# Gated mix sum shared with GpSimd, order of the first mix evacuation, and PSUM pool for the x1 transposes

A Trainium2 kernel in Tile, reviewed for correctness before it was run.

## The reference

~~~python
import math
import jax, jax.numpy as jnp
from jax import lax
import numpy as np
D_MODEL = 1024
BATCH = 1
SEQ = 256
DEPTH = 1
N_HEADS = 8
HEAD_DIM = 64
ATTN_WIDTH = N_HEADS * HEAD_DIM
MOBA_BLOCK = 256
MOBA_TOPK = 3
Q_CHUNK = 64
ROPE_THETA = 500000.0
ROT_DIM = HEAD_DIM // 4
CONV_GROUPS = 8
CONV_WIDTH = 512
CONV_K = 3
D_FF = 2816
FFN_CONV_K = 3
GATE_WIDTH = 2 * D_MODEL
IN_WIDTH = 3 * ATTN_WIDTH + 3 * CONV_WIDTH + GATE_WIDTH
DEEPNORM_ALPHA = (2.0 * DEPTH) ** 0.25
DEEPNORM_BETA = (8.0 * DEPTH) ** -0.25
LN_EPS = 1e-5
kernel_name = "hybrid_moba_shortconv_convffn_deepnorm"
def layer_norm(x, g, b):
    xf = x.astype(jnp.float32)
    mu = jnp.mean(xf, axis=-1, keepdims=True)
    var = jnp.mean(jnp.square(xf - mu), axis=-1, keepdims=True)
    y = (xf - mu) * lax.rsqrt(var + LN_EPS) * g.astype(jnp.float32) + b.astype(jnp.float32)
    return y.astype(x.dtype)
def causal_dwconv(x, w):
    k = w.shape[0]
    return lax.conv_general_dilated(
        x, w[:, None, :].astype(x.dtype), window_strides=(1,), padding=[(k - 1, 0)],
        dimension_numbers=("NWC", "WIO", "NWC"), feature_group_count=x.shape[-1])
def rope_tables(positions, dtype):
    inv_freq = ROPE_THETA ** (-jnp.arange(0, ROT_DIM, 2, dtype=jnp.float32) / ROT_DIM)
    ang = positions.astype(jnp.float32)[..., None] * inv_freq
    return jnp.cos(ang)[:, :, None, :].astype(dtype), jnp.sin(ang)[:, :, None, :].astype(dtype)
def apply_partial_rope(x, cos, sin):
    xr, xp = x[..., :ROT_DIM], x[..., ROT_DIM:]
    x1, x2 = xr[..., :ROT_DIM // 2], xr[..., ROT_DIM // 2:]
    rot = jnp.concatenate([x1 * cos - x2 * sin, x2 * cos + x1 * sin], axis=-1)
    return jnp.concatenate([rot, xp], axis=-1)
def moba_attention(q, k, v):
    bsz, s, h, dh = q.shape
    nb = -(-s // MOBA_BLOCK)
    s_pad = nb * MOBA_BLOCK
    pad = ((0, 0), (0, s_pad - s), (0, 0), (0, 0))
    k_blk = jnp.pad(k, pad).reshape(bsz, nb, MOBA_BLOCK, h, dh).transpose(0, 3, 1, 2, 4)
    v_blk = jnp.pad(v, pad).reshape(bsz, nb, MOBA_BLOCK, h, dh).transpose(0, 3, 1, 2, 4)
    k_mean = jnp.mean(k_blk.astype(jnp.float32), axis=3)
    topk = min(MOBA_TOPK, nb)
    scale = 1.0 / math.sqrt(dh)
    nqc = s // Q_CHUNK
    q_c = q.reshape(bsz, nqc, Q_CHUNK, h, dh).transpose(0, 1, 3, 2, 4).reshape(bsz * nqc, h, Q_CHUNK, dh)
    b_idx = jnp.repeat(jnp.arange(bsz, dtype=jnp.int32), nqc)
    c_idx = jnp.tile(jnp.arange(nqc, dtype=jnp.int32), bsz)
    head_ix = jnp.arange(h)[:, None, None]
    blk_ids = jnp.arange(nb, dtype=jnp.int32)
    in_blk = jnp.arange(MOBA_BLOCK, dtype=jnp.int32)
    in_chunk = jnp.arange(Q_CHUNK, dtype=jnp.int32)
    def chunk_body(args):
        qc, b, c = args
        kb, vb, km = k_blk[b], v_blk[b], k_mean[b]
        q_pos = c * Q_CHUNK + in_chunk
        own = (c * Q_CHUNK) // MOBA_BLOCK
        s_blk = jnp.einsum("hqd,hnd->hqn", qc.astype(jnp.float32), km)
        s_blk = jnp.where((blk_ids < own)[None, None, :], s_blk, -jnp.inf)
        _, sel = lax.top_k(s_blk, topk)
        valid = sel < own
        k_sel = kb[head_ix, sel]
        v_sel = vb[head_ix, sel]
        s_sel = jnp.einsum("hqd,hqjtd->hqjt", qc, k_sel, preferred_element_type=jnp.float32) * scale
        s_sel = jnp.where(valid[..., None], s_sel, -jnp.inf).reshape(h, Q_CHUNK, topk * MOBA_BLOCK)
        k_own = lax.dynamic_index_in_dim(kb, own, axis=1, keepdims=False)
        v_own = lax.dynamic_index_in_dim(vb, own, axis=1, keepdims=False)
        s_own = jnp.einsum("hqd,htd->hqt", qc, k_own, preferred_element_type=jnp.float32) * scale
        key_pos = own * MOBA_BLOCK + in_blk
        s_own = jnp.where(key_pos[None, None, :] <= q_pos[None, :, None], s_own, -jnp.inf)
        p = jax.nn.softmax(jnp.concatenate([s_sel, s_own], axis=-1), axis=-1).astype(v.dtype)
        p_sel = p[..., :topk * MOBA_BLOCK].reshape(h, Q_CHUNK, topk, MOBA_BLOCK)
        p_own = p[..., topk * MOBA_BLOCK:]
        return (jnp.einsum("hqjt,hqjtd->hqd", p_sel, v_sel)
                + jnp.einsum("hqt,htd->hqd", p_own, v_own))
    o = lax.map(chunk_body, (q_c, b_idx, c_idx))
    return o.reshape(bsz, nqc, h, Q_CHUNK, dh).transpose(0, 1, 3, 2, 4).reshape(bsz, s, h * dh)
def setup_inputs(seed: int = 0) -> dict:
    key = jax.random.key(seed)
    ks = jax.random.split(key, 16)
    f32 = jnp.float32
    nrm = lambda k, shape, s: jax.random.normal(k, shape, f32) * s
    return {
        "x": jax.random.normal(ks[0], (BATCH, SEQ, D_MODEL), f32),
        "positions": jnp.broadcast_to(jnp.arange(SEQ, dtype=jnp.int32), (BATCH, SEQ)),
        "w_in": nrm(ks[1], (DEPTH, D_MODEL, IN_WIDTH), D_MODEL ** -0.5),
        "b_gate": nrm(ks[2], (DEPTH, GATE_WIDTH), 0.1),
        "w_attn_out": nrm(ks[3], (DEPTH, ATTN_WIDTH, D_MODEL), ATTN_WIDTH ** -0.5),
        "conv_w_mix": nrm(ks[4], (DEPTH, CONV_K, CONV_WIDTH), CONV_K ** -0.5),
        "w_conv_out": nrm(ks[5], (DEPTH, CONV_WIDTH, D_MODEL), CONV_WIDTH ** -0.5),
        "w_o": nrm(ks[6], (DEPTH, D_MODEL, D_MODEL), DEEPNORM_BETA * D_MODEL ** -0.5),
        "ln1_g": 1.0 + nrm(ks[7], (DEPTH, D_MODEL), 0.02),
        "ln1_b": nrm(ks[8], (DEPTH, D_MODEL), 0.02),
        "w_up": nrm(ks[9], (DEPTH, D_MODEL, 2 * D_FF), D_MODEL ** -0.5),
        "conv_w_ffn": nrm(ks[10], (DEPTH, FFN_CONV_K, 2 * D_FF), FFN_CONV_K ** -0.5),
        "w_down": nrm(ks[11], (DEPTH, D_FF, D_MODEL), DEEPNORM_BETA * D_FF ** -0.5),
        "ln2_g": 1.0 + nrm(ks[12], (DEPTH, D_MODEL), 0.02),
        "ln2_b": nrm(ks[13], (DEPTH, D_MODEL), 0.02),
    }
def reference(x, positions, w_in, b_gate, w_attn_out, conv_w_mix, w_conv_out, w_o,
              ln1_g, ln1_b, w_up, conv_w_ffn, w_down, ln2_g, ln2_b):
    bsz, s, _ = x.shape
    cos, sin = rope_tables(positions, x.dtype)
    a = ATTN_WIDTH
    c = CONV_WIDTH
    for l in range(DEPTH):
        proj = x @ w_in[l]
        q = proj[..., 0:a].reshape(bsz, s, N_HEADS, HEAD_DIM)
        k = proj[..., a:2 * a].reshape(bsz, s, N_HEADS, HEAD_DIM)
        v = proj[..., 2 * a:3 * a].reshape(bsz, s, N_HEADS, HEAD_DIM)
        off = 3 * a
        gate_b = proj[..., off:off + c]
        gate_c = proj[..., off + c:off + 2 * c]
        h_in = proj[..., off + 2 * c:off + 3 * c]
        gates = jax.nn.sigmoid(proj[..., off + 3 * c:] + b_gate[l])
        g_att, g_cnv = gates[..., :D_MODEL], gates[..., D_MODEL:]
        q = apply_partial_rope(q, cos, sin)
        k = apply_partial_rope(k, cos, sin)
        y_att = moba_attention(q, k, v) @ w_attn_out[l]
        y_cnv = (gate_b * causal_dwconv(gate_c * h_in, conv_w_mix[l])) @ w_conv_out[l]
        mix = (g_att * y_att + g_cnv * y_cnv) @ w_o[l]
        x = layer_norm(DEEPNORM_ALPHA * x + mix, ln1_g[l], ln1_b[l])
        u = causal_dwconv(x @ w_up[l], conv_w_ffn[l])
        f = (jax.nn.silu(u[..., :D_FF]) * u[..., D_FF:]) @ w_down[l]
        x = layer_norm(DEEPNORM_ALPHA * x + f, ln2_g[l], ln2_b[l])
    return x
_drawn_inputs = setup_inputs
def setup_inputs(seed=0):
    import zlib
    import numpy as np
    out = dict(_drawn_inputs(seed))
    spreads = {}
    factors = {'b_gate': 5.188, 'ln1_g': 2.749, 'ln1_b': 2.867, 'ln2_g': 2.891, 'ln2_b': 2.747}
    for name, (base, spread) in spreads.items():
        noise = np.random.default_rng([zlib.crc32(name.encode()), seed]).standard_normal(out[name].shape)
        drawn = base * np.exp(spread * noise) if base else spread * noise
        out[name] = __import__('jax').numpy.asarray(drawn.astype(out[name].dtype))
    for name, factor in factors.items():
        out[name] = (out[name] * factor).astype(out[name].dtype)
    return out
~~~

## The kernel before

This version passed the check below.

~~~python
import math
from contextlib import ExitStack
import concourse.bass as bass
import concourse.tile as tile
from concourse import mybir
from concourse._compat import with_exitstack
F32 = mybir.dt.float32
F32R = mybir.dt.float32r
BF16 = mybir.dt.bfloat16
I32 = mybir.dt.int32
AF = mybir.ActivationFunctionType
ALU = mybir.AluOpType
P = 128
S = 256
D = 1024
KT = D // P
H = 8
HD = 64
AW = 512
CW = 512
DFF = 2816
NP = DFF // P
ALPHA = 2.0 ** 0.25
EPS = 1e-5
SCALE = 1.0 / math.sqrt(HD)
NEG = -1e30
INV_FREQ = [1.0, 0.1939227432012558, 0.03760603070259094, 0.007292664609849453,
            0.0014142135623842478, 0.00027424818836152554, 5.318295734468848e-05,
            1.0313385246263351e-05]
TWO_PI = 6.283185307179586
PI_LO = 3.1415925
MAGIC = 12582912.0
def two_pi_parts(n, bits):
    parts, rest = [], TWO_PI
    for _ in range(n):
        e = math.floor(math.log2(rest))
        q = 2.0 ** (e - bits + 1)
        c = math.floor(rest / q) * q
        parts.append(c)
        rest -= c
    parts.append(rest)
    return parts
CHUNK = 2048
PIECES = {0: (0, 256, 768, 1280, 1792), 1: (0, 768, 1792)}
OFF_B, OFF_C, OFF_H, OFF_G = 3 * AW, 3 * AW + CW, 3 * AW + 2 * CW, 3 * AW + 3 * CW
TAIL = 8
def plan():
    chunks, units, first = [], [], {}
    def chunk(*us):
        c, off = len(chunks), 0
        chunks.append([])
        for k, n, blocks in us:
            chunks[c].append(len(units))
            units.append((c, off, k, n, blocks))
            off += k * n
        assert off <= CHUNK
    def mark(name):
        first[name] = len(units)
    def cols(w, c0):
        chunk(*[(8, P, [(w, 0, 8, c0 + u * P, c0 + (u + 1) * P)]) for u in range(2)])
    def rows(w, k):
        chunk(*[(1, D, [(w, k + u, k + u + 1, 0, D)]) for u in range(2)])
    mark("qkv")
    for k in range(KT):
        chunk((1, S, [("xT", k, k + 1, 0, S)]),
              (2, 512, [("w_in", k, k + 1, 0, 1024)]),
              (1, 512, [("w_in", k, k + 1, 1024, 1536)]))
    for pr in range(2):
        for off in (OFF_H, OFF_C, OFF_B):
            mark((off, pr))
            cols("w_in", off + pr * 256)
    for pr in range(8):
        mark(("g", pr))
        cols("w_in", OFF_G + pr * 256)
    for half in range(2):
        for nm in ("ao", "co"):
            mark((nm, half))
            chunk(*[(4, 256, [(nm, 0, 4, half * 512 + u * 256, half * 512 + u * 256 + 256)]) for u in range(2)])
    mark("wo")
    for k in range(0, 8, 2):
        rows("w_o", k)
    mark("up0")
    for half in range(2):
        chunk(*[(2, 512, [("w_up", k, k + 1, c, c + 256) for k in (4 * half + 2 * u, 4 * half + 2 * u + 1)
                          for c in (0, DFF)]) for u in range(2)])
    for c in range(1, NP // 2):
        mark(("ug", c))
        cols("w_up", c * 256)
        mark(("uv", c))
        cols("w_up", DFF + c * 256)
        d = c - 1
        if 0 <= 2 * d < NP - TAIL:
            mark(("dn", d))
            rows("w_dn", 2 * d)
    for d in range((NP - TAIL) // 2, NP // 2):
        if ("dn", d) not in first:
            mark(("dn", d))
            rows("w_dn", 2 * d)
    return chunks, units, first
def transfers(chunks, units):
    out, at = [], 0
    for c, us in enumerate(chunks):
        end = units[us[-1]][1] + units[us[-1]][2] * units[us[-1]][3]
        cuts = PIECES.get(c, (0, end))
        assert cuts[-1] == end
        out.append([])
        for a, b in zip(cuts, cuts[1:]):
            out[c].append((a, b, at))
            at += P * (b - a)
    return out
@with_exitstack
def layer_kernel(ctx: ExitStack, tc: tile.TileContext, x, wpack, cpack, ln1_g, ln1_b, ln2_g, ln2_b, out):
    nc = tc.nc
    cst = ctx.enter_context(tc.tile_pool(name="cst", bufs=1))
    big = ctx.enter_context(tc.tile_pool(name="big", bufs=1))
    wp = ctx.enter_context(tc.tile_pool(name="wp", bufs=1))
    tmp = ctx.enter_context(tc.tile_pool(name="tmp", bufs=1))
    psum = ctx.enter_context(tc.tile_pool(name="psum", bufs=4, space=bass.MemoryType.PSUM))
    single = ExitStack()
    ps_pool = single.enter_context(tc.tile_pool(name="ps", bufs=4, space=bass.MemoryType.PSUM))
    ctx.enter_context(tc.manual_schedule())
    def acc_bank(name):
        return psum.tile([P, 512], F32, tag="acc", name=name)
    def ps_bank(name):
        return ps_pool.tile([P, 512], F32, tag="ps", name=name)
    def scratch(shape, name, bufs=None, tag="scr"):
        return tmp.tile(shape, F32, tag=tag, name=name, bufs=bufs or 6)
    xr = big.tile([P, 2, D], F32, tag="x", name="xr")
    RAW_BUFS, HL_BUFS = 3, 9
    chunks, plan_units, U = plan()
    blocks = transfers(chunks, plan_units)
    units = [dict(chunk=c, off=off, shape=(k, n), h=None, l=None) for c, off, k, n, _ in plan_units]
    raws = []
    XR_CHUNK = 20
    def issue_dma(c):
        while len(raws) <= c and len(raws) < len(chunks):
            i = len(raws)
            t = wp.tile([P, CHUNK], F32, tag="raw", name=f"raw{i}", bufs=RAW_BUFS)
            raws.append(t)
            for a, b, off in blocks[i]:
                nc.sync.dma_start(t[:, a:b], wpack[off:off + P * (b - a)].rearrange("(p n) -> p n", p=P))
            if i == XR_CHUNK:
                nc.sync.dma_start(xr, x[0].rearrange("(t p) d -> p t d", p=P))
    def alloc(u, part, tag):
        k, n = units[u]["shape"]
        units[u][part] = wp.tile([P, k, n], F32R, tag=tag, name=f"{tag}{u}", bufs=HL_BUFS)
    def split_start(u):
        issue_dma(units[u]["chunk"] + RAW_BUFS - 1)
        alloc(u, "h", "wh")
        alloc(u, "l", "wl")
    def split_h(u):
        issue_dma(units[u]["chunk"] + RAW_BUFS - 1)
        alloc(u, "h", "wh")
        nc.scalar.activation(units[u]["h"], raw_of(u), AF.Copy)
    def split_l(u):
        alloc(u, "l", "wl")
        nc.vector.tensor_tensor(units[u]["l"], raw_of(u), units[u]["h"].bitcast(F32), op=ALU.subtract)
    def raw_of(u):
        un = units[u]
        k, n = un["shape"]
        return raws[un["chunk"]][:, un["off"]:un["off"] + k * n].rearrange("p (k n) -> p k n", k=k)
    def split_part(u, k0, k1, eng=None):
        un = units[u]
        hl_split(un["h"][:, k0:k1], un["l"][:, k0:k1], raw_of(u)[:, k0:k1], eng)
    def split(u, eng=None):
        if u < len(units) and units[u]["h"] is None:
            split_start(u)
            split_part(u, 0, units[u]["shape"][0], eng)
        elif u < len(units) and units[u]["l"] is None:
            split_l(u)
    def low(l, src, h):
        nc.vector.tensor_tensor(l, src, h.bitcast(F32), op=ALU.subtract)
    def hl_split(h, l, src, eng=None):
        nc.scalar.activation(h, src, AF.Copy)
        (eng or nc.vector).tensor_tensor(l, src, h.bitcast(F32), op=ALU.subtract)
    zeros = cst.tile([P, P], BF16, name="zeros")
    nc.vector.memset(zeros, 0.0)
    ident = cst.tile([P, P], F32, name="ident")
    nc.gpsimd.memset(ident, 0.0)
    nc.gpsimd.affine_select(out=ident, in_=ident, compare_op=ALU.not_equal, fill=1.0, base=0,
                            pattern=[[-1, P]], channel_multiplier=1)
    issue_dma(1)
    warm = ps_bank("warm")
    def warm_up(n):
        for i in range(n):
            nc.tensor.matmul(warm[:, 0:P], zeros, zeros, start=True, stop=True)
    warm_up(30)
    mask = cst.tile([P, 384], F32, name="mask")
    nc.gpsimd.memset(mask, 0.0)
    nc.gpsimd.affine_select(out=mask[:, 256:384], in_=mask[:, 256:384], compare_op=ALU.is_ge, fill=NEG, base=0,
                            pattern=[[-1, P]], channel_multiplier=1)
    nc.gpsimd.affine_select(out=mask[:, 0:128], in_=mask[:, 0:128], compare_op=ALU.is_ge, fill=NEG, base=0,
                            pattern=[[-1, P]], channel_multiplier=1)
    MASK = [mask[:, 0:128], mask[:, 128:384]]
    PCOL = [slice(0, 128), slice(128, 384)]
    neghalf = cst.tile([P, 1], F32, name="neghalf")
    nc.gpsimd.memset(neghalf, -0.5)
    neghalf2 = cst.tile([P, 1], F32, name="neghalf2")
    invf = cst.tile([P, 8], F32, name="invf")
    for i, f in enumerate(INV_FREQ):
        nc.gpsimd.memset(invf[:, i:i + 1], f)
    consts = cst.tile([P, 162], F32, name="consts")
    nc.sync.dma_start(consts, cpack)
    posi = consts[:, 160:162].bitcast(I32)
    xT = big.tile([P, KT, 2, S], F32R, tag="xT", name="xT")
    xh, xl = xT[:, :, 0], xT[:, :, 1]
    def w_ffn(tap, j):
        return consts[:, tap * 44 + j:tap * 44 + j + 1]
    def bias_gate(j):
        return consts[:, 132 + j:133 + j]
    def w_mix(tap, j):
        return consts[:, 148 + tap * 4 + j:149 + tap * 4 + j]
    cs = cst.tile([P, 2, 2, 8], F32, name="cs")
    RT = {}
    def rope_tables(part):
        if part == 2:
            nc.scalar.activation(cs, RT["r"], AF.Sin)
            return
        parts = two_pi_parts(6, 4)
        if part == 1:
            n, r = RT["n"], RT["r"]
            for c in parts[1:]:
                nc.vector.scalar_tensor_tensor(r, n, -c, r, op0=ALU.mult, op1=ALU.add)
            nc.vector.tensor_scalar(r[:, 0], r[:, 0], math.pi / 2, None, op0=ALU.add)
            nc.vector.tensor_scalar(r, r, PI_LO, -PI_LO, op0=ALU.min, op1=ALU.max)
            return
        posf = cst.tile([P, 2], F32, name="posf")
        nc.vector.tensor_copy(posf, posi)
        ang = cst.tile([P, 2, 8], F32, name="ang")
        nc.vector.tensor_tensor(ang, posf[:, :, None].to_broadcast([P, 2, 8]),
                                invf[:, None, :].to_broadcast([P, 2, 8]), op=ALU.mult)
        n = RT["n"] = cst.tile([P, 2, 2, 8], F32, name="nrev")
        r = RT["r"] = cst.tile([P, 2, 2, 8], F32, name="rrem")
        for f, ph in ((0, 0.25), (1, 0.0)):
            nc.vector.tensor_scalar(n[:, f], ang, 1.0 / TWO_PI, ph, op0=ALU.mult, op1=ALU.add)
        nc.vector.tensor_scalar(n, n, MAGIC, MAGIC, op0=ALU.add, op1=ALU.subtract)
        for f in range(2):
            nc.vector.scalar_tensor_tensor(r[:, f], n[:, f], -parts[0], ang, op0=ALU.mult, op1=ALU.add)
    def mm3(o, ah, al, bh, bl, start, stop):
        nc.tensor.matmul(o, ah, bh, start=start, stop=False)
        nc.tensor.matmul(o, ah, bl, start=False, stop=False)
        nc.tensor.matmul(o, al, bh, start=False, stop=stop)
    def unit_rows(u, k0, banks, ah, al, first, last, ts=(0, 1)):
        un = units[u]
        nk = un["shape"][0]
        for t in ts:
            for k in range(nk):
                mm3(banks[t], ah[:, k0 + k, t * P:(t + 1) * P], al[:, k0 + k, t * P:(t + 1) * P],
                    un["h"][:, k, :], un["l"][:, k, :], first and k == 0, last and k == nk - 1)
    def cols_wide(u, bank, b, n0=0):
        un = units[u]
        for k in range(un["h"].shape[1]):
            nc.tensor.matmul(bank, un["h"][:, k, n0:n0 + P], b[:, k].rearrange("p a s -> p (a s)"), start=k == 0, stop=False)
    def cols_narrow(u, bank, b, n0=0):
        un = units[u]
        nk = un["l"].shape[1]
        for k in range(nk):
            nc.tensor.matmul(bank[:, 0:S], un["l"][:, k, n0:n0 + P], b[:, k, 0], start=False, stop=k == nk - 1)
    def cols_pair(u, second, banks, b):
        cols_wide(u, banks[-1], b)
        if second:
            cols_narrow(u - 1, banks[0], b)
            cols_narrow(u, banks[1], b)
    LA = 4
    qk = big.tile([P, 2, 2, AW], F32, tag="rows", name="qk")
    qkT = big.tile([P, 2, KT, S], F32R, tag="b16", name="qkT")
    vpt = big.tile([P, 3584], F32R, tag="c16", name="vpt")
    vp = vpt[:, 0:2048].rearrange("p (a t n) -> p a t n", a=2, t=2)
    PT = vpt[:, 2048:3584].rearrange("p (a j n) -> p a j n", a=2, j=2)
    aT = big.tile([P, 4, 2, S], F32R, tag="d8", name="aT")
    yT = big.tile([P, 4, 2, S], F32R, tag="e8", name="yT")
    def rope(t):
        xv = qk[:, t].rearrange("p a (h d) -> p (a h) d", d=HD)[:, :, 0:16].rearrange("p h (i f) -> p h i f", i=2)
        a = scratch([P, 16, 2, 8], f"ra{t}")
        b = scratch([P, 16, 2, 8], f"rb{t}")
        co = cs[:, 0, t][:, None, None, :].to_broadcast([P, 16, 2, 8])
        si = cs[:, 1, t][:, None, None, :].to_broadcast([P, 16, 2, 8])
        nc.vector.tensor_tensor(a, xv, co, op=ALU.mult)
        nc.vector.tensor_tensor(b, xv, si, op=ALU.mult)
        nc.vector.tensor_tensor(xv[:, :, 0, :], a[:, :, 0, :], b[:, :, 1, :], op=ALU.subtract)
        nc.vector.tensor_tensor(xv[:, :, 1, :], a[:, :, 1, :], b[:, :, 0, :], op=ALU.add)
    def qk_transpose(g2):
        b = ps_bank(f"qkt{g2}")
        for gi in range(2):
            g = 2 * g2 + gi
            for t in range(2):
                nc.tensor.transpose(b[:, gi * 256 + t * P:gi * 256 + (t + 1) * P],
                                    qk[:, t, g // 4, (g % 4) * P:(g % 4 + 1) * P], ident)
        QB[g2] = b.rearrange("p (g t) -> p g t", g=2)
    QB = {}
    def qk_h(g2):
        nc.scalar.activation(qkT[:, 0, 2 * g2:2 * g2 + 2, :], QB[g2], AF.Copy)
    def qk_l(g2):
        low(qkT[:, 1, 2 * g2:2 * g2 + 2, :], QB[g2], qkT[:, 0, 2 * g2:2 * g2 + 2, :])
    SB, SM, PR = {}, {}, {}
    def scores(p):
        SB[p] = [ps_bank(f"s{p}_{j}") for j in range(2)]
        for t in range(2):
            n = (t + 1) * P
            for a, b in ((0, 0), (0, 1), (1, 0)):
                for j in range(2):
                    hs = slice(j * HD, (j + 1) * HD)
                    nc.tensor.matmul(SB[p][j][:, t * 256:t * 256 + n], qkT[hs, a, p, t * P:(t + 1) * P],
                                     qkT[hs, b, 4 + p, 0:n], start=a + b == 0, stop=a == 1)
    def masked(p):
        st = tmp.tile([P, 16], F32, tag="st", name=f"st{p}", bufs=4)
        sm = scratch([P, 2, 384], f"sm{p}", tag="pr", bufs=2)
        for t in range(2):
            for j in range(2):
                nc.vector.tensor_tensor_reduce(
                    out=sm[:, j, PCOL[t]], in0=SB[p][j][:, t * 256:t * 256 + P * (t + 1)], in1=MASK[t], scale=SCALE,
                    scalar=-3.0e38, op0=ALU.add, op1=ALU.max, accum_out=st[:, 2 * t + j:2 * t + j + 1])
        nc.vector.tensor_scalar(st[:, 4:8], st[:, 0:4], -1.0, None, op0=ALU.mult)
        SM[p] = (sm, st)
    def exps(p):
        sm, st = SM[p]
        for t in range(2):
            for j in range(2):
                i = 2 * t + j
                nc.scalar.activation(sm[:, j, PCOL[t]], sm[:, j, PCOL[t]], AF.Exp, bias=st[:, 4 + i:5 + i],
                                     accum_out=st[:, 8 + i:9 + i])
        PR[p] = (sm, st)
    def normalize(p):
        pr, st = PR[p]
        nc.vector.reciprocal(st[:, 12:16], st[:, 8:12])
        for t in range(2):
            for j in range(2):
                i = 2 * t + j
                nc.vector.tensor_scalar(pr[:, j, PCOL[t]], pr[:, j, PCOL[t]], st[:, 12 + i:13 + i], None, op0=ALU.mult)
    def probs_T(p):
        pr = PR[p][0]
        for j in range(2):
            b = ps_bank(f"ptp{p}_{j}")
            nc.tensor.transpose(b[:, 0:128], pr[:, j, 256:384], ident)
            nc.tensor.transpose(b[:, 128:256], pr[:, j, 0:128], ident)
            nc.tensor.transpose(b[:, 256:384], pr[:, j, 128:256], ident)
            PR[p, j] = b
    def probs_h(p, j):
        nc.scalar.activation(PT[:, 0, j], PR[p, j][:, 0:384], AF.Copy)
    def probs_l(p, j):
        low(PT[:, 1, j], PR[p, j][:, 0:384], PT[:, 0, j])
    def attend(p):
        b = ps_bank(f"av{p}")
        vs = slice(p * P, (p + 1) * P)
        mm3(b, vp[:, 0, 0, vs], vp[:, 1, 0, vs], PT[:, 0, :, 128:384], PT[:, 1, :, 128:384], True, False)
        late = b.rearrange("p (j q) -> p j q", j=2)[:, :, 128:256]
        mm3(late, vp[:, 0, 1, vs], vp[:, 1, 1, vs], PT[:, 0, :, 0:128], PT[:, 1, :, 0:128], False, True)
        PR[p, "o"] = b
    def attend_h(p):
        for j in range(2):
            hs = slice(j * HD, (j + 1) * HD)
            nc.scalar.activation(aT[hs, p, 0, :], PR[p, "o"][hs, j * 256:(j + 1) * 256], AF.Copy)
    def attend_l(p):
        for j in range(2):
            hs = slice(j * HD, (j + 1) * HD)
            low(aT[hs, p, 1, :], PR[p, "o"][hs, j * 256:(j + 1) * 256], aT[hs, p, 0, :])
    beside = {}
    def at(u, part, f, *a):
        beside.setdefault(u, {}).setdefault(part, []).append((f, a))
    done = {"h": 0, "l": 0}
    SPLIT_LAST = U["up0"]
    def slot(u, products=None):
        if products:
            products()
        mine = beside.pop(u, {})
        for f, a in mine.get("pe", []) + mine.get("act", []):
            f(*a)
        while done["h"] <= min(u + LA + 1, SPLIT_LAST):
            if units[done["h"]]["h"] is None:
                split_h(done["h"])
            done["h"] += 1
        for f, a in mine.get("first", []):
            f(*a)
        while done["l"] <= min(u + LA, SPLIT_LAST):
            if units[done["l"]]["l"] is None:
                split_l(done["l"])
            done["l"] += 1
        for f, a in mine.get("dve", []):
            f(*a)
    def evac_rows(i, banks):
        for t in range(2):
            nc.scalar.activation(qk[:, t, i, :], banks[t], AF.Copy)
    def evac_v(banks):
        for t in range(2):
            hl_split(vp[:, 0, t], vp[:, 1, t], banks[t])
    C0 = U[(OFF_H, 0)]
    for t in range(2):
        at(C0 + t, "dve", rope, t)
    for g2 in (0, 2, 1, 3):
        at(C0 + 2, "pe", qk_transpose, g2)
        at(C0 + 3, "act", qk_h, g2)
        at(C0 + 3, "dve", qk_l, g2)
    for p in range(4):
        at(C0 + 7 + 5 * p, "dve", normalize, p)
    for p in range(4):
        s = C0 + 4 + 3 * p
        at(s, "pe", scores, p)
        at(s + 1, "dve", masked, p)
        at(s + 2, "act", exps, p)
        s = C0 + 7 + 5 * p
        at(s + 1, "pe", probs_T, p)
        for j in range(2):
            at(s + 2 + j, "act", probs_h, p, j)
            at(s + 2 + j, "dve", probs_l, p, j)
        at(s + 4, "pe", attend, p)
        at(s + 5, "act", attend_h, p)
        at(s + 5, "dve", attend_l, p)
    def x_split(k):
        issue_dma(k + RAW_BUFS - 1)
        hl_split(xh[:, k, :], xl[:, k, :], raws[k][:, 0:S])
    def qkv_split(k):
        if k < KT:
            x_split(k)
            u = U["qkv"] + 3 * k + 1
            if k < 3:
                split_start(u)
                split_part(u, 0, 1)
                split_part(u, 1, 2)
            split(u)
            split(u + 1)
    def qkv_weights(k, m):
        ua, ub = (units[U["qkv"] + 3 * k + 1 + e] for e in range(2))
        return (ub["h"][:, 0, :], ub["l"][:, 0, :]) if m == 2 else (ua["h"][:, m, :], ua["l"][:, m, :])
    banks = [[acc_bank(f"{m}{t}") for t in range(2)] for m in "qk"] + [[ps_bank(f"v{t}") for t in range(2)]]
    def qkv_passes(k, m, ts, ps):
        wh, wl = qkv_weights(k, m)
        for t in ts:
            for p in ps:
                nc.tensor.matmul(banks[m][t], (xl if p == 2 else xh)[:, k, t * P:(t + 1) * P], wl if p == 1 else wh,
                                 start=k == 0 and p == 0, stop=k == KT - 1 and p == 2)
    split_start(1)
    issue_dma(RAW_BUFS - 1)
    nc.vector.tensor_copy(xh[:, 0, :], raws[0][:, 0:S])
    nc.vector.tensor_tensor(xl[:, 0, :], raws[0][:, 0:S], xh[:, 0, :].bitcast(F32), op=ALU.subtract)
    w0, wh0, wl0 = raw_of(1), units[1]["h"], units[1]["l"]
    nc.vector.tensor_copy(wh0[:, 0], w0[:, 0])
    qkv_passes(0, 0, (0, 1), (0, 2))
    nc.vector.tensor_tensor(wl0[:, 0], w0[:, 0], wh0[:, 0].bitcast(F32), op=ALU.subtract)
    qkv_passes(0, 0, (0, 1), (1,))
    split_part(1, 1, 2)
    qkv_passes(0, 1, (0, 1), (0, 2, 1))
    split(2)
    qkv_passes(0, 2, (0, 1), (0, 2, 1))
    qkv_split(1)
    qkv_split(2)
    for k in range(1, KT):
        for m in range(3):
            if k >= KT - 2 and m < 2:
                split(C0 + 2 * (k - KT + 2) + m)
            qkv_passes(k, m, (0, 1), (0, 1, 2))
            if k == KT - 1:
                if m < 2:
                    evac_rows(m, banks[m])
                else:
                    evac_v(banks[m])
        qkv_split(k + 2)
        if 2 <= k <= 4:
            rope_tables(k - 2)
    done["h"] = done["l"] = C0 + 4
    CB = {}
    def conv_sum_act(nm, pr, e):
        if e == 0:
            CB["s", nm, pr] = scratch([P, 2, S], f"c{nm}{pr}")
        nc.scalar.activation(CB["s", nm, pr][:, e], CB[nm, pr][e][:, S:2 * S], AF.Copy)
    def conv_sum_dve(nm, pr, e):
        s = CB["s", nm, pr][:, e]
        nc.vector.tensor_tensor(s, CB[nm, pr][e][:, 0:S], s, op=ALU.add)
    def conv1(pr):
        z = scratch([P, 2, S + 2], f"z{pr}", tag="z", bufs=1)
        nc.vector.memset(z[:, :, 0:2], 0.0)
        nc.vector.tensor_tensor(z[:, :, 2:S + 2], CB["s", "c", pr], CB["s", "h", pr], op=ALU.mult)
        CB["z", pr] = z
    def conv2_act(pr):
        t = CB["t", pr] = scratch([P, 2, S], f"ct{pr}")
        for e in range(2):
            nc.scalar.activation(t[:, e], CB["z", pr][:, e, 2:S + 2], AF.Copy, scale=w_mix(2, 2 * pr + e))
    def conv2_dve(pr):
        z, t = CB["z", pr], CB["t", pr]
        for e in range(2):
            for tap in (1, 0):
                nc.vector.scalar_tensor_tensor(t[:, e], z[:, e, tap:S + tap], w_mix(tap, 2 * pr + e), t[:, e],
                                               op0=ALU.mult, op1=ALU.add)
    def conv3(pr):
        t = CB["t", pr]
        nc.vector.tensor_tensor(t, CB["s", "b", pr], t, op=ALU.mult)
    def conv4_act(pr):
        nc.scalar.activation(yT[:, 2 * pr:2 * pr + 2, 0, :], CB["t", pr], AF.Copy)
    def conv4_dve(pr):
        low(yT[:, 2 * pr:2 * pr + 2, 1, :], CB["t", pr], yT[:, 2 * pr:2 * pr + 2, 0, :])
    for pr, (c1, c2, c3, c4) in enumerate(((6, 10, 11, 13), (13, 16, 18, 21))):
        at(C0 + c1, "dve", conv1, pr)
        at(C0 + c2, "act", conv2_act, pr)
        at(C0 + c2, "dve", conv2_dve, pr)
        at(C0 + c3, "dve", conv3, pr)
        at(C0 + c4, "act", conv4_act, pr)
        at(C0 + c4, "dve", conv4_dve, pr)
        for nm, off in (("h", OFF_H), ("c", OFF_C), ("b", OFF_B)):
            for e in range(2):
                at(U[(off, pr)] + e + 2, "act", conv_sum_act, nm, pr, e)
                at(U[(off, pr)] + e + 2, "dve", conv_sum_dve, nm, pr, e)
    GB = {}
    gates = None
    def gate_sum_act(j):
        g = GB["s", j] = scratch([P, S], f"gs{j}", tag="gs", bufs=3)
        nc.scalar.activation(g, GB[j][:, S:2 * S], AF.Copy)
    def gate_sum_dve(j):
        g = GB["s", j]
        nc.vector.tensor_tensor(g, GB.pop(j)[:, 0:S], g, op=ALU.add)
    def gate(j):
        nc.scalar.activation(gates[:, j % 8, j // 8, :], GB.pop(("s", j)), AF.Sigmoid, bias=bias_gate(j))
    for j in range(16):
        u = U[("g", 0)] + j
        at(max(u + 3, C0 + 17), "act", gate, j)
        at(u + 2, "act", gate_sum_act, j)
        at(u + 2, "dve", gate_sum_dve, j)
    def two_units(u, names):
        banks = []
        for e in range(2):
            banks.append(acc_bank(names[e]))
            slot(u + e, lambda: cols_pair(u + e, e == 1, banks, xT))
        return banks
    for pr in range(2):
        for nm, off in (("h", OFF_H), ("c", OFF_C), ("b", OFF_B)):
            CB[nm, pr] = two_units(U[(off, pr)], [f"{nm}{pr}{e}" for e in range(2)])
    for j in range(0, 16, 2):
        if j == 2:
            gates = big.tile([P, 8, 2, S], F32, tag="b16", name="gates")
        GB[j], GB[j + 1] = two_units(U[("g", 0)] + j, [f"g{j + e}" for e in range(2)])
    ln1 = big.tile([P, 2, D], F32, tag="d8", name="ln1")
    for i, g in enumerate((ln1_g, ln1_b)):
        nc.gpsimd.dma_start(ln1[:, i, :], bass.AP(tensor=g.tensor, offset=g.offset, ap=[[0, P], [1, D]]))
    mT = big.tile([P, 2, KT, S], F32R, tag="c16", name="mT")
    single.close()
    pairs = ctx.enter_context(tc.tile_pool(name="pairs", bufs=2, space=bass.MemoryType.PSUM))
    def ps_pair(name):
        return pairs.tile([P, 2, 512], F32, tag="pair", name=name)
    M = {}
    def mix_act(i):
        t = M["t", i] = scratch([P, 2, S], f"m{i}")
        nc.scalar.activation(t, M[i][:, :, S:2 * S], AF.Copy)
    def mix_sum(i):
        t = M["t", i]
        nc.vector.tensor_tensor(t, M.pop(i)[:, :, 0:S], t, op=ALU.add)
    def mix_dve(i):
        t = M["t", i]
        nc.vector.tensor_tensor(t, gates[:, i], t, op=ALU.mult)
        nc.vector.tensor_tensor(t[:, 0], t[:, 0], t[:, 1], op=ALU.add)
    def mix_h(i):
        nc.scalar.activation(mT[:, 0, i, :], M["t", i][:, 0], AF.Copy)
    def mix_l(i):
        low(mT[:, 1, i, :], M.pop(("t", i))[:, 0], mT[:, 0, i, :])
    Y0 = U[("ao", 0)]
    def mixed(i):
        M[i] = ps_pair(f"y{i}")
        half, e, n0 = i // 4, i // 2 % 2, i % 2 * P
        parts = [(U[("co", half)] + e, M[i][:, 1], yT, n0), (U[("ao", half)] + e, M[i][:, 0], aT, n0)]
        if i == 0:
            for part in parts:
                cols_wide(*part)
                cols_narrow(*part)
        else:
            for f in (cols_wide, cols_narrow):
                for part in parts:
                    f(*part)
    for i in range(8):
        at(Y0 + i + 1, "act", mix_act, i)
        at(Y0 + i + 1, "first", mix_sum, i)
        at(Y0 + i + 1, "dve", mix_dve, i)
    for i in range(8):
        at(Y0 + i + 2, "act", mix_h, i)
        at(Y0 + i + 2, "dve", mix_l, i)
    for i in range(8):
        slot(Y0 + i, lambda: mixed(i))
    def norm_stats(r, stats, pieces):
        mv = tmp.tile([P, 4], F32, tag="mv", name="mv", bufs=4)
        nc.vector.bn_aggr(mv[:, 0:2], stats[:, 0:pieces, :])
        nc.gpsimd.tensor_tensor(mv[:, 3:4], mv[:, 1:2], neghalf, op=ALU.pow)
        return mv
    def norm_apply(o, r, mv, g, b):
        nc.vector.scalar_tensor_tensor(o, r, mv[:, 0:1], g, op0=ALU.subtract, op1=ALU.mult)
        nc.vector.scalar_tensor_tensor(o, o, mv[:, 3:4], b, op0=ALU.mult, op1=ALU.add)
    def norm_second(r, mv, ln, cs):
        nc.vector.scalar_tensor_tensor(r[:, cs], r[:, cs], mv[:, 3:4], ln[:, 1, cs], op0=ALU.mult, op1=ALU.add)
    def norm_first(r, mv, ln, cs):
        nc.vector.scalar_tensor_tensor(r[:, cs], r[:, cs], mv[:, 0:1], ln[:, 0, cs], op0=ALU.subtract, op1=ALU.mult)
    x1 = big.tile([P, 2, D], F32, tag="rows", name="x1")
    x1T = big.tile([P, KT, 2, S], F32R, tag="xT", name="x1T")
    def with_eps(stats):
        nc.vector.tensor_scalar(stats[:, 0, 2:3], stats[:, 0, 2:3], EPS * D, None, op0=ALU.add)
    def residual(t, nh, bank, res, r, stats, piece, c0, c1):
        nc.vector.scalar_tensor_tensor(r[:, c0:c1], res[:, t, c0:c1], ALPHA, bank[:, c0 - nh * 512:c1 - nh * 512],
                                       op0=ALU.mult, op1=ALU.add)
        nc.vector.bn_stats(stats[:, piece, :], r[:, c0:c1])
        if piece == 0:
            with_eps(stats)
    def norm1(t, r, stats):
        mv = norm_stats(r, stats, 2)
        for c in range(2):
            cc = slice(c * 512, (c + 1) * 512)
            norm_apply(x1[:, t, cc], r[:, cc], mv, ln1[:, 0, cc], ln1[:, 1, cc])
    def wo_rows(k, t, banks, nhs=(0, 1)):
        un = units[U["wo"] + k]
        for nh in nhs:
            mm3(banks[nh], mT[:, 0, k, t * P:(t + 1) * P], mT[:, 1, k, t * P:(t + 1) * P],
                un["h"][:, 0, nh * 512:(nh + 1) * 512], un["l"][:, 0, nh * 512:(nh + 1) * 512], k == 0, k == 7)
    r1 = [xr[:, t] for t in range(2)]
    st1 = [tmp.tile([P, 4, 6], F32, tag="stats", name=f"stats{t}", bufs=2) for t in range(2)]
    banks = [acc_bank(f"o0{nh}") for nh in range(2)]
    for k in range(8):
        slot(U["wo"] + k, lambda: wo_rows(k, 0, banks))
    for nh in range(2):
        residual(0, nh, banks[nh], xr, r1[0], st1[0], nh, nh * 512, nh * 512 + 512)
    norm1(0, r1[0], st1[0])
    nc.scalar.activation(neghalf2, neghalf, AF.Silu)
    banks = [acc_bank(f"o1{nh}") for nh in range(2)]
    for k in range(4):
        wo_rows(k, 1, banks)
        if k < 3:
            split(U["up0"] + 1 + k)
    for k in range(4, 8):
        wo_rows(k, 1, banks, (0,))
    XT = {}
    def x1_transpose(t, cs=(0, 1)):
        if t not in XT:
            XT[t] = ps_pair(f"x1t{t}")
        for c in cs:
            b = XT[t][:, c]
            for j in range(4):
                nc.tensor.transpose(b[:, j * P:(j + 1) * P], x1[:, t, (4 * c + j) * P:(4 * c + j + 1) * P], ident)
            hl_split(x1T[:, 4 * c:4 * c + 4, 0, t * P:(t + 1) * P], x1T[:, 4 * c:4 * c + 4, 1, t * P:(t + 1) * P],
                     b.rearrange("p (j t) -> p j t", j=4))
    ln2 = big.tile([P, 2, D], F32, tag="e8", name="ln2")
    for i, g in enumerate((ln2_g, ln2_b)):
        nc.gpsimd.dma_start(ln2[:, i, :], bass.AP(tensor=g.tensor, offset=g.offset, ap=[[0, P], [1, D]]))
    FT = {}
    PB = {}
    def f_tile(i):
        g = i // 8
        if g not in FT:
            FT[g] = big.tile([P, 8, 2, S], F32R, tag=("b16", "c16", "b16")[g], name=f"f{g}")
        return FT[g][:, i % 8]
    def ffn0_act(i):
        PB["b", i] = scratch([P, 2, S], f"fb{i}")
        nc.scalar.activation(PB["b", i], PB[i][:, :, S:2 * S], AF.Copy)
    def ffn0_dve(i):
        both = PB.pop(("b", i))
        nc.vector.tensor_tensor(both, PB[i][:, :, 0:S], both, op=ALU.add)
        PB[i] = both.rearrange("p a t -> p (a t)")
    def ffn1_act(i):
        PB["c", i] = [scratch([P, S], f"fc{i}_{a}", tag="fc", bufs=4) for a in range(2)]
        for a, j in ((0, i), (1, NP + i)):
            nc.scalar.activation(PB["c", i][a], PB[i][:, a * S:(a + 1) * S], AF.Copy, scale=w_ffn(2, j))
    def ffn1_dve(i):
        pb = PB[i]
        for a, j in ((0, i), (1, NP + i)):
            c = PB["c", i][a]
            nc.vector.scalar_tensor_tensor(c[:, 1:S], pb[:, a * S:a * S + S - 1], w_ffn(1, j), c[:, 1:S],
                                           op0=ALU.mult, op1=ALU.add)
            nc.vector.scalar_tensor_tensor(c[:, 2:S], pb[:, a * S:a * S + S - 2], w_ffn(0, j), c[:, 2:S],
                                           op0=ALU.mult, op1=ALU.add)
    def ffn2_act(i):
        PB["s", i] = scratch([P, S], f"fs{i}")
        nc.scalar.activation(PB["s", i], PB["c", i][0], AF.Silu)
    def ffn2_dve(i):
        PB["f", i] = scratch([P, S], f"ff{i}")
        nc.vector.tensor_tensor(PB["f", i], PB.pop(("s", i)), PB.pop(("c", i))[1], op=ALU.mult)
    def ffn3_act(i):
        nc.scalar.activation(f_tile(i)[:, 0, :], PB["f", i], AF.Copy)
    def ffn3_dve(i):
        ft = f_tile(i)
        nc.vector.tensor_tensor(ft[:, 1, :], PB.pop(("f", i)), ft[:, 0, :].bitcast(F32), op=ALU.subtract)
    FFN = ((ffn0_act, ffn0_dve), (ffn1_act, ffn1_dve), (ffn2_act, ffn2_dve), (ffn3_act, ffn3_dve))
    residual(1, 0, banks[0], xr, r1[1], st1[1], 0, 0, 512)
    x1_transpose(0)
    for k in range(4, 8):
        wo_rows(k, 1, banks, (1,))
    residual(1, 1, banks[1], xr, r1[1], st1[1], 1, 512, 1024)
    norm1(1, r1[1], st1[1])
    u0 = U["up0"]
    rows = {}
    def up0_rows(t):
        bank = acc_bank("up0_1") if t else ps_pair("up0_0")[:, 0]
        for c in range(4):
            if t == 0 and c == 3:
                x1_transpose(1, (0,))
            unit_rows(u0 + c, 2 * c, {t: bank}, x1T[:, :, 0], x1T[:, :, 1], c == 0, c == 3, ts=(t,))
        rr = scratch([P, 512], f"up0r_{t}")
        rows[t] = rr
        return bank, rr
    b0, r0 = up0_rows(0)
    x1_transpose(1, (1,))
    nc.scalar.activation(r0, b0, AF.Copy)
    for v in range(4, 8):
        split(u0 + v)
    b1, r1 = up0_rows(1)
    nc.scalar.activation(r1, b1, AF.Copy)
    for i in range(2):
        PB[i] = acc_bank(f"pb{i}")
    def up0_T(i):
        for a in range(2):
            for t in range(2):
                nc.tensor.transpose(PB[i][:, a * S + t * P:a * S + (t + 1) * P],
                                    rows[t][:, a * 256 + i * P:a * 256 + (i + 1) * P], ident)
    dacc = [[acc_bank(f"d{t}{nh}") for nh in range(2)] for t in range(2)]
    def down(i, ts=(0, 1), nhs=(0, 1)):
        un = units[U[("dn", i // 2)] + i % 2]
        ft = f_tile(i)
        for t in ts:
            for nh in nhs:
                mm3(dacc[t][nh], ft[:, 0, t * P:(t + 1) * P], ft[:, 1, t * P:(t + 1) * P],
                    un["h"][:, 0, nh * 512:(nh + 1) * 512], un["l"][:, 0, nh * 512:(nh + 1) * 512],
                    i == 0, i == NP - 1 or (t == 1 and nh == 1 and i == NP - TAIL - 1))
    def down_part(i, bank, c):
        un = units[U[("dn", i // 2)] + i % 2]
        ft = f_tile(i)
        mm3(bank[:, 0:256], ft[:, 0, P:2 * P], ft[:, 1, P:2 * P],
            un["h"][:, 0, c * 256:(c + 1) * 256], un["l"][:, 0, c * 256:(c + 1) * 256], i == NP - TAIL, i == NP - 1)
    pending = []
    def take(n):
        out = []
        for stage, i in list(pending):
            if len(out) < n and i not in [p for _, p in out]:
                out.append((stage, i))
                pending.remove((stage, i))
        return out
    seq = []
    for c in range(1, NP // 2):
        for e in range(2):
            i = 2 * c + e
            seq.append(("g", i, U[("ug", c)] + e))
            seq.append(("v", i, U[("uv", c)] + e))
            d = i - 3
            if 0 <= d < NP - TAIL:
                seq.append(("d", d, U[("dn", d // 2)] + d % 2))
    for d in range(NP - TAIL, NP):
        seq.append(("t", d, U[("dn", d // 2)] + d % 2))
    done = {"h": u0 + 8 - seq[0][2], "l": u0 + 8 - seq[0][2]}
    def slot(k, stages):
        for st, i in stages:
            FFN[st][0](i)
        la = LA if k < 20 else LA + 1
        while done["h"] < min(len(seq), k + la + 2):
            split_h(seq[done["h"]][2])
            done["h"] += 1
        while done["l"] < min(len(seq), k + la + 1):
            split_l(seq[done["l"]][2])
            done["l"] += 1
        for st, i in stages:
            FFN[st][1](i)
    tail_from = next(k for k, s in enumerate(seq) if s[0] == "t")
    for k, (kind, i, u) in enumerate(seq[:tail_from]):
        if kind == "g":
            pair, first_unit = ps_pair(f"pb{i}"), u
            cols_wide(u, pair[:, 0], x1T)
        elif kind == "v":
            cols_wide(u, pair[:, 1], x1T)
            cols_narrow(first_unit, pair[:, 0], x1T)
            cols_narrow(u, pair[:, 1], x1T)
            PB[i] = pair
        else:
            down(i)
        if k == 0:
            up0_T(0)
            up0_T(1)
            pending.extend([(st, p) for p in range(2) for st in (1, 2, 3)])
        stages = take(2 if k > 11 or len(pending) > 6 else 1)
        if kind == "v":
            stages.insert(0, (0, i))
            pending.extend([(st, i) for st in (1, 2, 3)])
        slot(k, stages)
    def finish(t):
        r = x1[:, t]
        stats = tmp.tile([P, 4, 6], F32, tag="stats", name=f"rstats{t}", bufs=2)
        if t == 0:
            for k in range(TAIL):
                down(NP - TAIL + k, (t,))
                slot(tail_from + k, take(2))
            assert not pending
            for nh in range(2):
                residual(t, nh, dacc[t][nh], x1, r, stats, nh, nh * 512, nh * 512 + 512)
        else:
            for i in range(NP - TAIL, NP):
                down(i, (t,), (0,))
            nc.vector.scalar_tensor_tensor(r[:, 512:1024], x1[:, t, 512:1024], ALPHA, dacc[t][1], op0=ALU.mult, op1=ALU.add)
            for c in range(2):
                residual(t, 0, dacc[t][0], x1, r, stats, c, c * 256, c * 256 + 256)
            for c in range(2, 4):
                bank = ps_pair(f"e{c}")[:, 0]
                for i in range(NP - TAIL, NP):
                    down_part(i, bank, c)
                nc.vector.tensor_tensor(r[:, c * 256:c * 256 + 256], r[:, c * 256:c * 256 + 256], bank[:, 0:256], op=ALU.add)
                nc.vector.bn_stats(stats[:, c, :], r[:, c * 256:c * 256 + 256])
        mv = norm_stats(r, stats, 2 if t == 0 else 4)
        if t == 0:
            for c in range(2):
                cc = slice(c * 512, (c + 1) * 512)
                norm_apply(r[:, cc], r[:, cc], mv, ln2[:, 0, cc], ln2[:, 1, cc])
                nc.sync.dma_start(out[0, t * P:(t + 1) * P, cc], r[:, cc])
            return
        for c in range(2):
            norm_first(r, mv, ln2, slice(c * 512, c * 512 + 512))
        for cc, queue in ((slice(0, 640), nc.sync), (slice(640, D), nc.scalar)):
            norm_second(r, mv, ln2, cc)
            queue.dma_start(out[0, t * P:(t + 1) * P, cc], r[:, cc])
    for t in range(2):
        finish(t)
_INS = ['x', 'ln1_g', 'ln1_b', 'ln2_g', 'ln2_b']
def packed(inputs):
    import numpy as np
    f = {k: np.asarray(v) for k, v in inputs.items()}
    mats = dict(xT=f["x"][0].T, w_in=f["w_in"][0], ao=f["w_attn_out"][0], co=f["w_conv_out"][0], w_o=f["w_o"][0],
                w_up=f["w_up"][0], w_dn=f["w_down"][0])
    chunks, units, _ = plan()
    rows = np.zeros((len(chunks), P, CHUNK), np.float32)
    for c, off, k, n, blocks in units:
        for w, k0, k1, c0, c1 in blocks:
            m = (k1 - k0) * (c1 - c0)
            rows[c, :, off:off + m] = mats[w][k0 * P:k1 * P, c0:c1].reshape(k1 - k0, P, c1 - c0).transpose(1, 0, 2).reshape(P, m)
            off += m
    wpack = np.concatenate([rows[c, :, a:b].ravel() for c, cuts in enumerate(transfers(chunks, units)) for a, b, _ in cuts])
    cpack = np.concatenate([f["conv_w_ffn"][0].reshape(3, 2 * NP, P).transpose(2, 0, 1).reshape(P, 6 * NP),
                            f["b_gate"][0].reshape(16, P).T,
                            f["conv_w_mix"][0].reshape(3, 4, P).transpose(2, 0, 1).reshape(P, 12),
                            f["positions"][0].astype(np.int32).reshape(2, P).T.copy().view(np.float32)], axis=1)
    return dict(wpack=wpack, cpack=np.ascontiguousarray(cpack))
def kernel(**inputs):
    import numpy as np
    import concourse.bacc as bacc
    from concourse.bass_utils import run_bass_kernel_spmd
    nc = bacc.Bacc("TRN2", target_bir_lowering=False, num_devices=1)
    arrays, aps = {}, {}
    for name, a in {**{n: np.ascontiguousarray(inputs[n]) for n in _INS}, **packed(inputs)}.items():
        arrays[f"in_{name}"] = a
        aps[name] = nc.dram_tensor(f"in_{name}", a.shape, mybir.dt.from_np(a.dtype), kind="ExternalInput").ap()
    o = nc.dram_tensor("out_0", (1, S, D), F32, kind="ExternalOutput").ap()
    with tile.TileContext(nc) as tc:
        layer_kernel(tc, *(aps[n] for n in ("x", "wpack", "cpack", "ln1_g", "ln1_b", "ln2_g", "ln2_b")), o)
    r = run_bass_kernel_spmd(nc, [arrays], core_ids=[0])
    return r.results[0]["out_0"]
~~~

## The change

The change takes load off VectorE in the stretch where the attention and convolution outputs are gated and summed: the final add of the two gated halves goes to GpSimd, which is otherwise almost idle there. For the first mix tile, the PSUM sum is issued after the weight splits instead of before them. The x1 transposes move from the two-bank pair pool to single accumulator banks, each with its own tile, so the pair slots stay free for the up-projection.

~~~diff
--- before.py
+++ after.py
@@ -543,9 +543,9 @@
         nc.vector.tensor_tensor(t, M.pop(i)[:, :, 0:S], t, op=ALU.add)
     def mix_dve(i):
         t = M["t", i]
         nc.vector.tensor_tensor(t, gates[:, i], t, op=ALU.mult)
-        nc.vector.tensor_tensor(t[:, 0], t[:, 0], t[:, 1], op=ALU.add)
+        nc.gpsimd.tensor_tensor(t[:, 0], t[:, 0], t[:, 1], op=ALU.add)
     def mix_h(i):
         nc.scalar.activation(mT[:, 0, i, :], M["t", i][:, 0], AF.Copy)
     def mix_l(i):
         low(mT[:, 1, i, :], M.pop(("t", i))[:, 0], mT[:, 0, i, :])
@@ -563,9 +563,9 @@
                 for part in parts:
                     f(*part)
     for i in range(8):
         at(Y0 + i + 1, "act", mix_act, i)
-        at(Y0 + i + 1, "first", mix_sum, i)
+        at(Y0 + i + 1, "first" if i else "dve", mix_sum, i)
         at(Y0 + i + 1, "dve", mix_dve, i)
     for i in range(8):
         at(Y0 + i + 2, "act", mix_h, i)
         at(Y0 + i + 2, "dve", mix_l, i)
@@ -618,14 +618,11 @@
         if k < 3:
             split(U["up0"] + 1 + k)
     for k in range(4, 8):
         wo_rows(k, 1, banks, (0,))
-    XT = {}
     def x1_transpose(t, cs=(0, 1)):
-        if t not in XT:
-            XT[t] = ps_pair(f"x1t{t}")
         for c in cs:
-            b = XT[t][:, c]
+            b = acc_bank(f"x1t{t}{c}")
             for j in range(4):
                 nc.tensor.transpose(b[:, j * P:(j + 1) * P], x1[:, t, (4 * c + j) * P:(4 * c + j + 1) * P], ident)
             hl_split(x1T[:, 4 * c:4 * c + 4, 0, t * P:(t + 1) * P], x1T[:, 4 * c:4 * c + 4, 1, t * P:(t + 1) * P],
                      b.rearrange("p (j t) -> p j t", j=4))
~~~

## The check

The check is the build for the chip, then a run in the instruction-level simulator with its race detector on. The run must end, and the outputs must be finite and agree with the reference within bounds. The ways it can end:

A. it passes
B. a data race: two accesses to the same memory (SBUF, PSUM or DRAM) that nothing orders, a PSUM bank conflict among them
C. a semaphore race: a wait that different increments can meet, or an increment or clear that is not ordered with a wait and can change what the wait sees
D. deadlock or hang: instructions wait on each other for ever, whether the build finds the cycle, the simulator stops, or the run times out
E. NaN or inf turns up in an output or on the way
F. wrong values: finite, but they differ from the reference by more than the check allows
G. a read of memory that was never written or still holds another tile's data, or an access out of bounds
H. the build refuses the kernel: no space, an operand or instruction that the hardware rules do not allow, or a check of the builder such as low-precision accumulation
I. the chip stops the program with an error

## The review, before the run

**PSUM for the transposes: safe.** The "acc" tag has 4 slots.
- First writes now run o00, o01, o10, o11, x1t00, x1t01, x1t10, x1t11, up0_1, pb0, pb1, then the four `dacc` banks.
- x1t00 and x1t01 need the o00 and o01 slots. Both `residual(0, ...)` reads come before `x1_transpose(0)`.
- o11 is still an open accumulation group during `x1_transpose(0)`, but it holds its own bank, so the transposes cannot clear its written-bits.
- x1t10 and x1t11 come after `residual(1, 1, ...)`, when every older bank has been read.
- Four tiles were added to a tag of 4 slots. `PB[1]` is read at k=2, before `down(0)` at k=4.
- The pair pool now holds fewer tiles: y0..y7, up0_0, pb2 onward.

**`mix_sum(0)` in "dve": safe.** It is registered before `mix_dve(0)`, so `M["t", 0]` holds the sum first. The splits ahead of it need only ACT work already issued and wl slots of units whose products are done.

**The GpSimd add itself: safe as an operation.** All operands are fp32 in SBUF, with no PSUM access. The in-place output has the same access pattern as `in0`. Dependencies DVE multiply → GpSimd add → `mix_h` → `mix_l` are tracked. The numerics are a plain fp32 add.

**GpSimd queue order: the doubtful place.** Shortly before the mix loop the code issues `nc.gpsimd.dma_start(ln1[:, i, :], ...)`. `ln1` has tag "d8" in a `bufs=1` pool, and `aT` holds that slot. `aT` is read by every `mixed(i)` through `(U[("ao", half)] + e, M[i][:, 0], aT, n0)`. The ln1 DMA therefore cannot get its slot until `mixed(7)` has run on TensorE.

In the old version this cost nothing: the next GpSimd instruction was the `pow` in `norm_stats`. Now eight adds sit behind that DMA on the same queue. The whole kernel is under `tc.manual_schedule()`, which suggests each engine keeps its written order. A DMA's wait is held by the issuing sequencer, as the Trainium skill's page "DMA: Bandwidth & Descriptors" states, so it blocks the adds behind it.

Tracing with that order:
- Slot Y0+1: ACT runs `mix_act(0)`; DVE runs `mix_sum(0)` and the gate multiply. The GpSimd add for i=0 waits behind the ln1 DMA.
- Slot Y0+2: `mixed(2)` runs, since y0 is released. ACT runs `mix_act(1)`, then `mix_h(0)`, which needs the add for i=0. ACT stops there.
- DVE runs `mix_sum(1)`, the pending low splits and the multiply for i=1, then stops at `mix_l(0)`, which needs `mix_h(0)`.
- `mixed(3)` runs, since y1 is released. `mixed(4)` needs y2's pair slot (`bufs=2`), so it needs `mix_act(2)`, which is behind `mix_h(0)` on ACT.

The cycle closes: ln1 DMA → release of `aT` → `mixed(4..7)` → `mix_act(2)` → `mix_h(0)` → GpSimd add 0 → ln1 DMA. More scratch buffers would not break it. Moving the ln1 load after the mix loop would.

The only escape is a scheduler that lets ready GpSimd adds overtake the blocked DMA despite the manual schedule. The old code already relies on a blocked DMA not stopping other engines: the ln1 load itself, and raw loads issued before the previous chunk's last `split_l`. Nothing in it needs reordering within one engine. The hand-tuned "act", "first" and "dve" lists also make sense only if written order holds.

**Other checks.** `mix_h(7)` is issued at wo+1 and `wo_rows(7)` at wo+7. The scratch tag has 6 slots with about three mix tiles live. No new shapes or uninitialised reads appear.

Least trust: the GpSimd add in `mix_dve` behind the ln1 loads.

A 0.19, B 0.02, C 0.01, D 0.71, E 0.01, F 0.02, G 0.01, H 0.02, I 0.01
Forecast: D

## The result

The version deadlocked.

~~~text
DeadlockException: Deadlock detected!
Tile ln1_1436 (needed by I-1437, InstDMACopy from kernel.py::531) is waiting for a slot of tag 'd8' of pool 'big' (bufs=1); all of that tag's slots are held by aT_149.
Tile raw28_1550 (needed by I-1551, InstDMACopy from kernel.py::141) is waiting for a slot of tag 'raw' of pool 'wp' (bufs=3); all of that tag's slots are held by raw25_1365, raw26_1427, raw27_1491.
Tile y4_1560 (needed by I-1561, InstMatmult from kernel.py::253) is waiting for a slot of tag 'pair' of pool 'pairs' (bufs=2); all of that tag's slots are held by y2_1501, y3_1530.
If the tiles on a line above must be live at the same time, raise bufs= for their tag or give some of them another tag.
  line 833, in kernel: with tile.TileContext(nc) as tc:
~~~

## The repair

A later version passed the same check. Against the failing version:

~~~diff
--- before.py
+++ after.py
@@ -526,9 +526,6 @@
         if j == 2:
             gates = big.tile([P, 8, 2, S], F32, tag="b16", name="gates")
         GB[j], GB[j + 1] = two_units(U[("g", 0)] + j, [f"g{j + e}" for e in range(2)])
-    ln1 = big.tile([P, 2, D], F32, tag="d8", name="ln1")
-    for i, g in enumerate((ln1_g, ln1_b)):
-        nc.gpsimd.dma_start(ln1[:, i, :], bass.AP(tensor=g.tensor, offset=g.offset, ap=[[0, P], [1, D]]))
     mT = big.tile([P, 2, KT, S], F32R, tag="c16", name="mT")
     single.close()
     pairs = ctx.enter_context(tc.tile_pool(name="pairs", bufs=2, space=bass.MemoryType.PSUM))
@@ -571,6 +568,9 @@
         at(Y0 + i + 2, "dve", mix_l, i)
     for i in range(8):
         slot(Y0 + i, lambda: mixed(i))
+    ln1 = big.tile([P, 2, D], F32, tag="d8", name="ln1")
+    for i, g in enumerate((ln1_g, ln1_b)):
+        nc.gpsimd.dma_start(ln1[:, i, :], bass.AP(tensor=g.tensor, offset=g.offset, ap=[[0, P], [1, D]]))
     def norm_stats(r, stats, pieces):
         mv = tmp.tile([P, 4], F32, tag="mv", name="mv", bufs=4)
         nc.vector.bn_aggr(mv[:, 0:2], stats[:, 0:pieces, :])
~~~

## Which parts matter

Each of these was run through the same check:

- only the part of the repair at lines 574 to 574 (from `def norm_stats(r, stats, pieces):`) of the failing version: deadlocked, as before

## Why

**The fault.** Two pieces of code meet on GpSimd. The change moved the second step of `mix_dve` there: `nc.gpsimd.tensor_tensor(t[:, 0], t[:, 0], t[:, 1], op=ALU.add)`. The unchanged ln1 load, `nc.gpsimd.dma_start(ln1[:, i, :], ...)`, is written on GpSimd before the mix loop, so it stands ahead of every one of these adds.

**Why the load waits.** `ln1` uses tag "d8" in pool `big` with `bufs=1`, and `aT` holds the only slot. The load is written before the loop `slot(Y0 + i, lambda: mixed(i))`, and each `mixed(i)` reads `aT`. The slot is therefore free only after `mixed(7)`, which is written later.

**How the circle closes**, in code order:
- `plan()` makes 24 qkv units, 12 conv units and 16 gate units, so `Y0` is 52.
- ln1 DMA on GpSimd: waits for `mixed(7)`.
- Slot Y0+1: `mix_act(0)`, `mix_sum(0)` and the VectorE multiply can run. The GpSimd add for i=0 is behind the ln1 DMA.
- Slot Y0+2: `mix_act(1)` runs on ScalarE, then `mix_h(0)` waits for that add. Behind it is the high split of unit 59. VectorE does `mix_sum(1)`, the low split of unit 58 and the next multiply, then stops at `mix_l(0)`, which reads what `mix_h(0)` writes.
- Slot Y0+3: `mixed(3)` writes y3 into the slot that y1 left. `mix_act(2)` is behind `mix_h(0)` on ScalarE.
- Slot Y0+4: `mixed(4)` needs the slot of y2, which `mix_act(2)` and `mix_sum(2)` have not read.

So `mixed(4)` and all later mixes wait, and with them the release of `aT`.

**The message.** The ln1 line is one end of the circle, and the y4 line, held by y2 and y3, is the other.

The raw28 line is a consequence. Chunks 22 to 25 hold the four "ao"/"co" groups, so raw25 holds units 58 and 59. Raw28 is requested in slot Y0+3 by the high split of unit 60. Raw25 cannot be freed because the splits of unit 59 stand behind `mix_h(0)` and `mix_l(0)`. The advice to raise `bufs=` was not run for any tag: a second "d8" slot, if SBUF had room for it, would end the wait of the ln1 load, while more "raw" slots would leave the circle as it is.

**Why the older version passed.** The same load blocked GpSimd for the same stretch, but the next compute instruction there was the `pow` in `norm_stats`, which no mix needs.

**The repair.** It removes the load from before the loop and writes it after. The adds for i=0 to 6, issued in slots Y0+1 to Y0+7, now precede it on GpSimd. The add for i=7 belongs to slot Y0+8 and follows the load, but the load waits for the readers of `aT`, the last of them `mixed(7)`, and none of them needs that add. The circle is gone, so this is a cure.

The run of parts shows that adding the later load alone, with the early one left in place, still deadlocks. The removal is the part that breaks the circle, and the added lines give `norm1` its `ln1` again. The removal alone was not run.

The other two edits of the change, `"first" if i else "dve"` and the `acc_bank` transposes, stay in the passing version, and no step of the circle above depends on them.

**Not settled.** The message does not name the blocked add. That GpSimd keeps its written order is inferred from `tc.manual_schedule()`, from the old version passing, and from the repair that only moves the load. Returning the add to VectorE with the early load kept was not run in the presence of the other two edits.

## On a chip

The build refuses the program, so this version never reaches a chip. An instruction stream in the same order and with the same waits would be expected to hang (not run): the Trainium skill's page "DMA: Bandwidth & Descriptors" says that a DMA's semaphore wait is held by the issuing sequencer before dispatch, so the adds behind the load on GpSimd would never start.

## The review in hindsight

The forecast D was right, and the cause named fits the ln1 and y4 lines of the message, which does not name the add. The deciding step was "Now eight adds sit behind that DMA on the same queue", joined to the observation that `aT` is read by every `mixed(i)`. The trace to "`mixed(4)` needs y2's pair slot (`bufs=2`)" matches the y4 line of the message, and the suggested move of the load after the mix loop is the repair that passed.

The review's statement about semaphore waits tells what a chip would do. The reported wait is for a slot and was found at build, where the ground is the order kept under `tc.manual_schedule()`, which the review also named.

One small gap remains. The review ended ScalarE's trace at `mix_h(0)` and did not follow the high split of unit 59 behind it, so the raw28 line was not predicted. The loop `while done["h"] <= min(u + LA + 1, SPLIT_LAST)` in `slot` shows that split.

## What to carry to other kernels

When an instruction moves to another engine in a hand-ordered kernel, read what already stands ahead of it on that engine, above all a load whose tile reuses a slot. Find the last reader of the tile that holds the slot, and check whether that reader depends, through banks or other engines, on the moved instruction. An early prefetch that blocks an idle engine is harmless only while nothing behind it is needed to free its slot. Write the load after the last reader of the old tile.
